# A change to a kernel

A Trainium2 kernel in raw Bass. Each change is traced through the code before it is run; then its result is given, and at the end why.

## The inputs

From the reference program:

~~~python
D_MODEL = 2048
BATCH = 1
SEQ = 256
DEPTH = 1
ATTN_WIDTH = D_MODEL // 2
ATTN_HEAD_DIM = 128
ATTN_HEADS = ATTN_WIDTH // ATTN_HEAD_DIM
DILATED_BRANCHES = ((128, 1), (512, 4), (2048, 16))
ROPE_THETA = 500000.0
ROPE_DIM = ATTN_HEAD_DIM // 4
HG_WIDTH = D_MODEL - ATTN_WIDTH
HG_EXPAND = 128
HG_HEADS = HG_WIDTH // HG_EXPAND
HG_CHUNK = 64
MIX_WIDTH = ATTN_WIDTH + HG_WIDTH
IN_COLS = 3 * ATTN_WIDTH + 4 * HG_WIDTH
D_FF = 4 * D_MODEL
N_MOD = 6
EPS = 1e-6
N_MIXERS = 3
SB_HEADS = 16
SB_HEAD_DIM = D_MODEL // SB_HEADS
SB_WIDTH = SB_HEADS * SB_HEAD_DIM
Q_BLOCK = 128
GM_CHUNK = 128
GM_GROUPS = 16
GM_WIDTH = D_MODEL
GM_GROUP_DIM = GM_WIDTH // GM_GROUPS
SSD_INNER = 2 * D_MODEL
SSD_HEAD_DIM = 64
SSD_HEADS = SSD_INNER // SSD_HEAD_DIM
SSD_GROUPS = 8
SSD_HPG = SSD_HEADS // SSD_GROUPS
SSD_STATE = 128
SSD_CONV = 4
SSD_CHUNK = 128
SSD_CONV_DIM = SSD_INNER + 2 * SSD_GROUPS * SSD_STATE
SSD_PROJ = SSD_INNER + SSD_CONV_DIM + SSD_HEADS
def setup_inputs(seed=0):
    out = dict(first_inputs(seed))
    for name, value in second_inputs(seed + 1).items():
        if name != "x":
            out[name + "_2"] = value
    return out
def setup_inputs(seed=0):
    import zlib
    import numpy as np
    out = dict(_drawn_inputs(seed))
    spreads = {}
    factors = {'norm1_w': 4.108,
     'q_norm_w': 8.0,
     'k_norm_w': 8.0,
     'attn_out_norm_w': 4.353,
     'hg_lb_logits': 6.899,
     'hg_norm_w': 6.569,
     'norm_mix_g_2': 4.396,
     'norm_mlp_g_2': 3.654,
     'sb_q_norm_g_2': 8.0,
     'sb_k_norm_g_2': 8.0}
    for name, (base, spread) in spreads.items():
        noise = np.random.default_rng([zlib.crc32(name.encode()), seed]).standard_normal(out[name].shape)
        drawn = base * np.exp(spread * noise) if base else spread * noise
        out[name] = __import__('jax').numpy.asarray(drawn.astype(out[name].dtype))
    for name, factor in factors.items():
        out[name] = (out[name] * factor).astype(out[name].dtype)
    return out
~~~

## The kernel

This version passes the check below. Parts that the changes do not touch are left out, as marked.

~~~python
from contextlib import ExitStack
import concourse.bass as bass
import numpy as np
from concourse import mybir
F32 = mybir.dt.float32
F32R = mybir.dt.float32r
I32 = mybir.dt.int32
U8 = mybir.dt.uint8
ALU = mybir.AluOpType
ACT = mybir.ActivationFunctionType
AX_X = mybir.AxisListType.X
P = 128
S, D = 256, 2048
T = S // P
KT = D // P
NC_ = 512
CH = 4
HD = 128
GH = NC_ // HD
AW = D // 2
HW = D - AW
NU = 4 * D // NC_
EPS = 1e-6
HALF = HD // 8
THETA = 500000.0
NEG = -1e30
SCALE = float(HD) ** -0.5
HG_GROUPS, AT_GROUPS, SB_GROUPS = HW // NC_, AW // NC_, D // NC_
PROJ0 = 0
OUT0 = PROJ0 + 4 * HG_GROUPS + 3 * AT_GROUPS
MLP0 = OUT0 + D // NC_
QKV0 = MLP0 + 2 * NU
WO0 = QKV0 + 3 * SB_GROUPS
# ... lines 34 to 36 left out
RB = {"attn_out": (0, 8), "hgw": (8, 1), "lb": (9, 16), "nmix": (25, 16), "nmlp": (41, 16), "c": (57, 16)}
NRB = 73
SHIFT1, SCALE1, GATE1, SHIFT2, SCALE2, GATE2 = range(6)
# ... lines 40 to 54 left out
WIDE, NARROW, TAIL = (6, 7, 4, 5, 2, 3), (6, 7), (2, 3, 7, 4, 5)
EARLY1, LATE1 = (4, 5, 6, 7), (0, 1, 2, 3)
EARLY4, LATE4 = (0, 1, 2, 3, 4, 5), (6, 7)
ALL = tuple(range(KT // 2))
# ... lines 59 to 64 left out
def build(nc, a, out):
    ctx = ExitStack()
    with ctx:
        def sb(name, shape, dt=F32, c=ctx):
            return c.enter_context(nc.sbuf_tensor(name, shape, dt))
        def sem(name):
            return ctx.enter_context(nc.semaphore(name))
        X = sb("X", [P, T, D])
        to_line_a = sb("to_line_a", [P, 96])
        A_hi, A_lo = sb("A_hi", [P, KT, S], F32R), sb("A_lo", [P, KT, S], F32R)
# ... lines 75 to 82 left out
        colA, colB = sb("colA", [P, P]), sb("colB", [P, NRB])
        mod = sb("mod", [P, 6, KT])
        g1, g2, gmix, zero_c, one_c = (sb(n, [P, KT]) for n in ("g1", "g2", "gmix", "zero_c", "one_c"))
# ... lines 86 to 97 left out
        MIX = sb("MIX", [P, T, D], c=over)
        QN, KN, VN, GN = (sb(n, [P, T, NC_], c=over) for n in ("QN", "KN", "VN", "GN"))
        qT, bT, kT, E0 = (sb(n, [P, GH, S], c=over) for n in ("qT", "bT", "kT", "E0"))
# ... lines 101 to 103 left out
        MS = sb("MS", [P, 2, D], c=start)
        ada_raw = sb("ada_raw", [P, CH, D], c=start)
        start.close()
        H_hi, H_lo = sb("H_hi", [P, 2, CH, S], F32R), sb("H_lo", [P, 2, CH, S], F32R)
        ACC = sb("ACC", [P, T, D])
        RE, SQ = sb("RE", [P, T, NC_]), sb("SQ", [P, T, NC_])
        gate_w = sb("gate_w", [P, 2, D])
        SEL = sb("SEL", [P, 7 * 32])
        ada_ring = X[:, :, :].rearrange("p t (h n) -> p (t h) n", n=2 * NC_)
        DT = ada_acc[:, 1, :, :]
# ... lines 114 to 116 left out
        E1 = MIX[:, 0, 0:D // 2].rearrange("p (h s) -> p h s", h=GH)
        QK = MIX[:, 1, 0:D // 2].rearrange("p (h s) -> p h s", h=GH)
        PS = ctx.enter_context(nc.psum_tensor("PS", [P, 8, NC_], F32))
        params_in, bcast_in, x_in = sem("params_in"), sem("bcast_in"), sem("x_in")
        sbw_in = sem("sbw_in")
        raw_in = [sem(f"raw_in{j}") for j in range(CH)]
        hi_rdy, lo_rdy, chunk_done = sem("hi_rdy"), sem("lo_rdy"), sem("chunk_done")
        pool_const, dve_const, act_const, pe_const = (sem(n) for n in ("pool_const", "dve_const", "act_const", "pe_const"))
        ada_in = [sem(f"ada_in{j}") for j in range(CH)]
        ada_used, ada_sum, arg_rdy = sem("ada_used"), sem("ada_sum"), sem("arg_rdy")
        ring_in = [sem(f"ring_in{j}") for j in range(CH)]
        parts_rdy = sem("parts_rdy")
        gate_w_in, gate_w_used = [sem(f"gate_w_in{i}") for i in range(2)], sem("gate_w_used")
# ... lines 130 to 136 stand in the diff
        q_sig, f_rdy, g_sig = (sem(n) for n in ("q_sig", "f_rdy", "g_sig"))
        hg_tr, lv_rdy, lv_mm, lv_cp = (sem(n) for n in ("hg_tr", "lv_rdy", "lv_mm", "lv_cp"))
        o_mm, o_sq, o_out = sem("o_mm"), sem("o_sq"), sem("o_out")
        sq_act, n_rdy, n_tr = sem("sq_act"), sem("n_rdy"), sem("n_tr")
        s_mm, s_max, p_exp, p_rdy, pT_mm, pT_rdy, pv_mm, pv_out = (
            sem(n) for n in ("s_mm", "s_max", "p_exp", "p_rdy", "pT_mm", "pT_rdy", "pv_mm", "pv_out"))
        stored = sem("stored")
        pairs = (0, 2, 4)
        def bank(i, lo=0, hi=NC_):
            return PS[:, i, lo:hi]
        def heads_t(tile, i):
            return tile[:, 2 * i:2 * i + 2, :].rearrange("p h s -> p (h s)")
        def split_hi(act, B, j):
            act.wait_ge(raw_in[j], 16 * (B + 1))
            if not isinstance(B, int) or B >= 1:
                act.wait_ge(chunk_done, 4 * (B - 1) + j + 1)
            act.activation(w_hi[:, j, :, :], raw[:, j, :, :], ACT.Copy).then_inc(hi_rdy, 1)
        def split_lo(dve, B, j):
            dve.wait_ge(hi_rdy, 4 * B + j + 1)
            dve.tensor_tensor(w_lo[:, j, :, :], raw[:, j, :, :], w_hi[:, j, :, :].bitcast(F32),
                              ALU.subtract).then_inc(lo_rdy, 1)
        def chunk(pe, B, j, pair, hi, lo, start, stop):
            pe.wait_ge(lo_rdy, 4 * B + j + 1)
            for t in range(T):
                for k in range(CH):
                    h, l = hi(k, t), lo(k, t)
                    first, last = start and k == 0, stop and k == CH - 1
                    pe.matmul(bank(pair + t), h, w_hi[:, j, k, :], start=first, stop=False)
# ... lines 165 to 167 left out
        def square_chunk(pe, B0, order, pos, take):
            b, k = order[pos]
            mine = [x for x, (b_, _) in enumerate(order) if b_ == b]
            if pos == mine[0]:
                take(b % 3)
            chunk(pe, B0 + pos // CH, pos % CH, pairs[b % 3], lambda i, t: A_hi[:, CH * k + i, P * t:P * t + P],
                  lambda i, t: A_lo[:, CH * k + i, P * t:P * t + P], pos == mine[0], pos == mine[-1])
        def last_of(order, b):
            return max(x for x, (b_, _) in enumerate(order) if b_ == b) + 1
        def a_chunk(pe, B, j, pair, turned=None):
            if turned is not None:
                pe.wait_ge(a_lo, KT // 2 * turned + 2 * (j + 1))
            chunk(pe, B, j, pair, lambda k, t: A_hi[:, CH * j + k, P * t:P * t + P],
                  lambda k, t: A_lo[:, CH * j + k, P * t:P * t + P], j == 0, j == CH - 1)
        def turn_pe(pe, n, src, steps=ALL, first=0, banks=WIDE):
            for pos, i in enumerate(steps):
# ... lines 184 to 190 stand in the diff
                mm.then_inc(a_tr, 1)
        def block_steps(b):
            return {"steps": (2 * b, 2 * b + 1), "first": 2 * b}
        def normalise(act, src, dst, c):
            for t in range(T):
# ... lines 196 to 202 stand in the diff
                    normalise(act, *norm, c)
# ... lines 204 to 237 stand in the diff
                self.base, self.n = 0, 0
        jobs = Jobs()
        def rsqrt(dve, w, mul, add, meanwhile=None):
            dve.drain()
            dve.tensor_scalar(ssq[:, 0:w], ssq[:, 0:w], mul, add, ALU.mult, ALU.add).then_inc(sum_rdy, 1)
            jobs.n += 1
# ... lines 244 to 248 left out
        def _(sp):
            pa, pb = setup[:, 0:P], setup[:, P:2 * P]
            rows = [(pa, RA["b_ada"], a["b_ada"]), (pa, RA["norm1"], a["norm1_w"]), (pa, RA["norm2"], a["norm2_w"]),
                    (pb, RB["attn_out"], a["attn_out_norm_w"]), (pb, RB["hgw"], a["hg_norm_w"]),
                    (pb, RB["lb"], a["hg_lb_logits"]), (pb, RB["nmix"], a["norm_mix_g_2"]),
                    (pb, RB["nmlp"], a["norm_mlp_g_2"]), (pb, RB["c"], a["c"])]
            for tile, (r0, n), src in rows:
                sp.dma_start(tile[r0:r0 + n, :], src.rearrange("a (r p) -> (a r) p", p=P)).then_inc(params_in, 16)
# ... lines 257 to 261 left out
            sp.dma_start(X[:, :, :], a["x"].rearrange("a (t p) d -> p (a t) d", p=P)).then_inc(x_in, 16)
# ... lines 263 to 267 left out
            def load(B, j, src):
                if isinstance(B, int) and B == 0 and j == 2:
                    sp.wait_ge(a_tr, KT // 2)
                if not isinstance(B, int) or B >= 1:
                    sp.wait_ge(lo_rdy, 4 * (B - 1) + j + 1)
                sp.dma_start(raw[:, j, :, :], src).then_inc(raw_in[j], 16)
# ... lines 274 to 286 left out
            def square(B0, w, order, ada):
                v = w.rearrange("a (j k p) (b n) -> p (a j) k b n", j=CH, p=P, n=NC_)
                for pos, (b, k) in enumerate(order):
# ... lines 290 to 294 left out
                    if ada and pos == 2 * CH - 1:
# ... lines 296 to 299 left out
                        sp.dma_start(X[:, :, :], a["x"].rearrange("a (t p) d -> p (a t) d", p=P)).then_inc(x_in, 16)
            def mlp(M, w1, w2, gates):
# ... lines 302 to 315 left out
                first = KT // 2 + 1 if gates else 0
# ... lines 317 to 344 left out
            for b in range(D // NC_):
                cols = slice(NC_ * b, NC_ * b + NC_)
                sp.wait_ge(acc_read, 4 * 2 * NU + 2 * 2 - 3 + b)
                sp.dma_start(out[:, :, cols].rearrange("a (t p) n -> p (a t) n", p=P), X[:, :, cols]).then_inc(stored, 16)
# ... lines 349 to 361 left out
        def _(pool):
            def const(ins):
                ins.then_inc(pool_const, 1)
# ... lines 365 to 371 left out
            for f in range(HALF):
                ins = pool.memset(invf[:, f:f + 1], float(np.float32(THETA ** (-2.0 * f / (2 * HALF)))))
# ... lines 374 to 398 left out
            pool.wait_ge(a_tr, 3 * KT // 2)
            for t in range(T):
                pool.memset(ACC[:, t, :], 0.0).then_inc(acc_read, 1)
            for b in range(D // NC_):
# ... lines 403 to 407 left out
                pool.drain()
                pool.tensor_tensor(X[:, :, cols], X[:, :, cols], ACC[:, :, cols], ALU.add).then_inc(x_block, 1)
# ... lines 410 to 412 left out
        def _(act):
            act.wait_ge(dve_const, 1)
            act.activation(sc[:, :], colB[:, RB["c"][0]:NRB], ACT.Sigmoid).then_inc(act_const, 1)
# ... lines 416 to 419 left out
            act.activation(cos[:, :, :], ang, ACT.Sin, scale=0.5).then_inc(act_const, 1)
            def hg_own(g, B0, s):
# ... lines 422 to 435 left out
                if s == 12:
# ... lines 437 to 439 left out
                    act.activation(VN[:, :, :], PS[:, 0:2, :], ACT.Copy).then_inc(pair_read[0], 1)
            def hg_stage(g, B0, s):
                if s == 0:
# ... lines 443 to 445 left out
                    act.activation(GN[:, :, :], PS[:, 2:4, :], ACT.Sigmoid).then_inc(g_sig, 1)
# ... lines 447 to 449 left out
            def from_pair(dst, p, func, by_row):
                if not by_row:
                    return act.activation(dst[:, :, :], PS[:, 2 * p:2 * p + 2, :], func)
                for t in range(T):
                    ins = act.activation(dst[:, t, :], bank(2 * p + t), func, scale=row_r[:, t:t + 1])
                return ins
            def at_own(n, B0, s, by_row=False):
# ... lines 457 to 474 left out
                if s == 11:
                    act.wait_ge(n_tr, 2 * n + 2)
                    for i in range(2):
                        c = act.activation(heads_t(kT, i), bank(2 + i), ACT.Copy, scale=wk_b[:, 0:1] if by_row else 1.0)
# ... lines 479 to 481 left out
            def at_stage(n, B0, s, stick):
                if s == 0:
# ... lines 484 to 488 left out
                    from_pair(VN, 2, ACT.Copy, stick).then_inc(pair_read[2], 1)
                if s >= 2 and s % 2 == 0 and s <= 2 * GH:
                    h = s // 2 - 1
                    if stick:
                        act.wait_ge(s_mm, 4 * n + h + 1)
                        act.activation(E0f[:, 0:384], bank(6, 0, 384), ACT.Abs)
                        act.drain()
                        act.activation(E0f[:, 0:384], E0f[:, 0:384], ACT.Exp, scale=-1.0)
                        act.drain()
                        act.activation(E0f[:, 0:384], E0f[:, 0:384], ACT.Ln, bias=one_c[:, 0:1]).then_inc(p_exp, 1)
                    else:
                        act.wait_ge(s_max, 4 * n + h + 1)
                        act.wait_ge(pT_mm, 4 * n + h)
                        act.activation(E0f[:, 384:512], E0f[:, 0:128], ACT.Exp, bias=nmx[:, 0:1])
                        act.activation(E0f[:, 512:768], E0f[:, 128:384], ACT.Exp, bias=nmx[:, 1:2]).then_inc(p_exp, 1)
                if s >= 3 and s % 2 == 1 and s <= 2 * GH + 1:
                    h = (s - 3) // 2
                    if stick:
                        act.wait_ge(arg_rdy, 4 * (n - AT_GROUPS) + h + 1)
                        act.activation(AMf[:, 0:384], AMf[:, 0:384], ACT.Exp).then_inc(pT_rdy, 1)
                    else:
                        act.wait_ge(pT_mm, 4 * n + h + 1)
                        act.activation(AMf[:, 0:384], bank(7, 0, 384), ACT.Copy).then_inc(pT_rdy, 1)
# ... lines 512 to 518 stand in the diff
            for i, (kind, idx, B0, nb) in enumerate(groups):
                for s in range(CH * nb):
                    if i:
                        pk, pi, pB, _ = groups[i - 1]
# ... lines 523 to 540 stand in the diff
                gate(b, b, (QN, KN)[b // 2][:, b % 2, :])
                if b == 1:
                    split_hi(act, OUT0 + 2, 3)
            for B in (OUT0 + 3, OUT0 + 4):
                for j in range(CH):
                    split_hi(act, B, j)
            def mlp(m, M):
                def relu(B, U, pair):
# ... lines 549 to 553 left out
                    else:
                        for t in range(T):
                            ins = act.activation(RE[:, t, :], bank(pair + t), ACT.Relu, scale=rstd[:, t:t + 1])
                        ins.then_inc(relu_rdy, 1)
                def up(B, U):
                    for j in range(CH):
                        split_hi(act, B + 1, j)
                    relu(B, U, 0)
                def turn(U, par):
                    act.wait_ge(h_tr, U + 1)
                    act.activation(H_hi[:, par, :, :].rearrange("p k s -> p (k s)"), PS[:, 6:8, :],
                                   ACT.Copy).then_inc(h_hi, 1)
                def down(B, U, par, end=False):
                    for j in range(CH):
                        if not end:
                            split_hi(act, B + 1, j)
                        if j == 1 and par is not None:
                            turn(U + 1, par)
                for j in range(CH):
                    split_hi(act, M + 1, j)
# ... lines 574 to 576 left out
                for j in range(CH):
                    split_hi(act, M + 2, j)
                    if j == 1:
                        turn(NU * m, 0)
                relu(M + 1, NU * m + 1, 0)
                down(M + 2, NU * m, 1)
                with act.Fori(0, NU // 2 - 1) as i:
# ... lines 584 to 600 stand in the diff
                    if not first:
                        at_stage(AT_GROUPS + g - 1, B0 - 3, s, True)
                    at_own(AT_GROUPS + g, B0, s, True)
                    split_hi(act, B0 + s // CH + 1, s % CH)
# ... lines 605 to 617 stand in the diff
            d = dve.drain
            def root(junk):
                for t in range(T):
                    dve.tensor_tensor_reduce(junk[:, t, :], X[:, t, :], X[:, t, :], 1.0, 0.0, ALU.mult, ALU.add,
                                             ssq[:, t:t + 1])
                rsqrt(dve, T, 1.0 / D, EPS)
            rtf = rt[:, :, :].rearrange("p i n -> p (i n)")
            def block_squares(b, ready=0):
                if ready:
                    dve.wait_ge(x_block, ready)
                for t in range(T):
                    xs = X[:, t, NC_ * b:NC_ * (b + 1)]
                    d()
                    dve.tensor_tensor_reduce(rtf, xs, xs, 1.0, 0.0, ALU.mult, ALU.add, ssq_blocks[:, b, t:t + 1])
            def root_of_blocks():
                d()
                dve.tensor_reduce(ssq[:, 0:T], ssq_blocks[:, :, :].rearrange("p b t -> p t b"), AX_X, ALU.add)
# ... lines 635 to 640 left out
            dve.tensor_copy(colB[:, :], bank(6, P, P + NRB)).then_inc(dve_const, 1)
            d()
            l0 = RB["lb"][0]
            dve.tensor_tensor(lbt[:, 16:24], colB[:, l0:l0 + 8], colB[:, l0 + 8:l0 + 16], ALU.max)
            d()
            dve.tensor_tensor(lbt[:, 0:8], colB[:, l0:l0 + 8], lbt[:, 16:24], ALU.subtract)
            dve.tensor_tensor(lbt[:, 8:16], colB[:, l0 + 8:l0 + 16], lbt[:, 16:24], ALU.subtract).then_inc(dve_const, 1)
# ... lines 648 to 690 left out
            dve.tensor_tensor(sc[:, :], sc[:, :], colB[:, RB["c"][0]:NRB], ALU.mult)
            dve.tensor_tensor(lbt[:, 16:24], lbt[:, 0:8], lbt[:, 8:16], ALU.add)
            dve.tensor_copy(gmix[:, 0:8], colB[:, 0:8])
            dve.tensor_scalar(gmix[:, 8:16], one_c[:, 0:8], colB[:, 8:9], None, ALU.mult)
# ... lines 695 to 697 left out
            dve.tensor_scalar(cos[:, :, :], cos[:, :, :], -2.0, 1.0, ALU.mult, ALU.add)
# ... lines 699 to 704 left out
            for h in range(2):
                for k in range(KT):
                    sl = ada_raw[:, k % CH, :]
                    dve.wait_ge(ada_in[k % CH], 16 * (h * (KT // CH) + k // CH + 1))
                    if k == 0:
                        ins = dve.tensor_scalar(MS[:, h, :], sl, sc[:, k:k + 1], None, ALU.mult)
                    else:
                        ins = dve.scalar_tensor_tensor(out=MS[:, h, :], in0=sl, scalar=sc[:, k:k + 1],
                                                       in1=MS[:, h, :], op0=ALU.mult, op1=ALU.add)
                    ins.then_inc(ada_used, 1)
                    dve.wait_ge(ada_used, CH + KT * h + k + 1)
            def modulation(sec0, sec1):
                n = KT * (sec1 - sec0)
                dve.tensor_tensor(mod[:, sec0:sec1, :].rearrange("p s k -> p (s k)"), bank(6, 0, n),
                                  colA[:, KT * sec0:KT * sec1], ALU.add).then_inc(mod_rdy, 1)
            def scale(g_, sec, nm):
# ... lines 721 to 727 stand in the diff
            def ada_collect(n, acc):
                d()
                dve.transpose(rtf, acc)
                d()
                ins = dve.tensor_reduce(ada_part[:, n, :], rtf.rearrange("p (b c) -> p b c", c=32), AX_X, ALU.add)
                if n in (ADA_EARLY - 1, ADA_BLOCKS - 1):
                    ins.then_inc(parts_rdy, 1)
                d()
            def ada_sums(q):
                k, acc = q % KT, ada_acc[:, q // KT % 2, :, :].rearrange("p c n -> p (c n)")
                dve.wait_ge(ring_in[q % CH], 16 * (q // CH + 1))
                if k == 0:
                    ins = dve.tensor_scalar(acc, ada_ring[:, q % CH, :], sc[:, k:k + 1], None, ALU.mult)
                else:
                    dve.wait_ge(ring_used, q)
                    ins = dve.scalar_tensor_tensor(out=acc, in0=ada_ring[:, q % CH, :], scalar=sc[:, k:k + 1],
                                                   in1=acc, op0=ALU.mult, op1=ALU.add)
                ins.then_inc(ring_used, 1)
            def selector(Z):
# ... lines 747 to 749 left out
                dve.tensor_tensor(Z[:, 96:128], ident[:, 0:32], ident[:, 32:64], ALU.add)
                for c in (64, 96):
                    d()
                    ins = dve.tensor_tensor(Z[:, 96:128], Z[:, 96:128], ident[:, c:c + 32], ALU.add)
                ins.then_inc(sel_rdy, 1)
# ... lines 755 to 761 left out
            def hg_own(g, B0, s):
# ... lines 763 to 766 left out
                if s == 14:
# ... lines 768 to 770 left out
                    for h in range(GH):
                        hh = GH * g + h
                        ins = dve.tensor_scalar(E0[:, h, :], bank(h // 2, S * (h % 2), S * (h % 2) + S),
                                                lb1[:, hh:hh + 1], lb[:, hh:hh + 1], ALU.mult, ALU.add)
                    ins.then_inc(pair_read[0], 1)
                    d()
                    dve.tensor_scalar(kT[:, :, :], E0[:, :, :], -1.0, 1.0, ALU.mult, ALU.add).then_inc(f_rdy, 1)
# ... lines 778 to 794 left out
            def hg_stage(g, B0, s):
                if s == 1:
                    dve.wait_ge(g_sig, g + 1)
                    dve.tensor_tensor(GN[:, :, :], PS[:, 2:4, :], GN[:, :, :], ALU.mult).then_inc(pair_read[1], 1)
# ... lines 799 to 802 left out
                if 0 <= s - 1 < NLV:
# ... lines 804 to 808 left out
                    src = PS[:, b:b + 2, :].rearrange("p b (h s) -> p (b h) s", s=P)
# ... lines 810 to 814 left out
                    elif w >= 32:
                        for r in range(0, P, 2 * w):
                            ins = dve.tensor_copy(both[r:r + w, :, r + w:r + 2 * w], src[r:r + w, :, r + w:r + 2 * w])
                        ins.then_inc(lv_cp, 1)
                    else:
                        m = lv_mask[:, LEVELS.index(w), :].unsqueeze(1).to_broadcast([P, 2 * GH, P])
                        dve.copy_predicated(both, m, src).then_inc(lv_cp, 1)
                    d()
                if s == 11:
# ... lines 824 to 829 left out
                    dve.tensor_tensor(MIX[:, :, AW + NC_ * g:AW + NC_ * (g + 1)],
                                      E1.rearrange("p h s -> p (h s)").rearrange("p (t n) -> p t n", t=T),
                                      GN[:, :, :], ALU.mult).then_inc(o_out, 1)
            def head_norm(n, which, tile, b, w, scale2, rope, by_row, meanwhile):
# ... lines 834 to 840 left out
                ins = dve.tensor_tensor(wide(tile[:, :, :]), wide(PS[:, b:b + 2, :]),
                                        rstd[:, 0:8].unsqueeze(2).to_broadcast([P, 8, HD]), ALU.mult)
                if rope:
# ... lines 844 to 855 left out
                    for t in range(T):
# ... lines 857 to 859 left out
                        ins = dve.tensor_tensor(v[:, :, HALF:2 * HALF], r[2], r[3], ALU.add)
                ins.then_inc(n_rdy, 1)
# ... lines 862 to 871 left out
            def at_stage(n, s, stick, col):
                d()
                if s >= 4 and s % 2 == 0 and s <= 2 * GH + 2:
                    h = s // 2 - 2
                    dve.wait_ge(pv_mm, 4 * n + h + 1)
                    dst, src = MIX[:, :, col(h)], bank(7, 0, 2 * HD).rearrange("p (t d) -> p t d", t=T)
                    if stick:
                        dve.tensor_copy(dst, src).then_inc(pv_out, 1)
# ... lines 880 to 882 left out
                if s >= 2 and s % 2 == 0 and s <= 2 * GH:
                    h = s // 2 - 1
                    if stick:
# ... lines 886 to 888 left out
                        dve.scalar_tensor_tensor(out=AMf[:, 384:768], in0=bank(6, 0, 384), scalar=0.0,
                                                 in1=E0f[:, 0:384], op0=ALU.min, op1=ALU.subtract).then_inc(s_max, 1)
# ... lines 891 to 896 left out
                    else:
# ... lines 898 to 905 left out
                        for t, (c0, c1_) in enumerate(((0, 128), (128, 384))):
                            pp = E0f[:, 384 + c0:384 + c1_]
                            ins = dve.tensor_tensor_reduce(pp, pp, count[:, c0:c1_], 1.0, 0.0, ALU.mult, ALU.add,
                                                           l_[:, t:t + 1])
                        ins.then_inc(p_rdy, 1)
# ... lines 911 to 913 left out
                if stick and s >= 3 and s % 2 == 1 and s <= 2 * GH + 1:
                    h = (s - 3) // 2
                    dve.wait_ge(pT_mm, 4 * n + h + 1)
                    dve.tensor_tensor(AMf[:, 0:384], AMf[:, 384:768], bank(7, 0, 384), ALU.subtract).then_inc(arg_rdy, 1)
            turn_dve(dve, 0, g1, mod[:, SHIFT1, :], GN,
                     between={1: lambda: split_lo(dve, 0, 0), 4: lambda: split_lo(dve, 0, 1)})
# ... lines 920 to 923 left out
            for i, (kind, idx, B0, nb) in enumerate(groups):
                for s in range(CH * nb):
                    if i:
                        pk, pi, pB, _ = groups[i - 1]
                        if pk == "hg":
                            hg_stage(pi, pB, s)
                        else:
                            at_stage(pi, s, False, lambda h: slice(NC_ * pi + HD * h, NC_ * pi + HD * (h + 1)))
                    hg_own(idx, B0, s) if kind == "hg" else at_own(idx, B0, s, True)
                    if kind == "hg" or s not in (4, 8):
# ... lines 934 to 940 stand in the diff
                        split_lo(dve, B + 1 + (s - 3) // CH, (s - 3) % CH)
                    if turn == 1:
                        ada_slot(CH * OUT0 + s - 2)
                d()
            selector(SEL[:, :])
            tail(AT_GROUPS - 1, False, lambda h: slice(AW - NC_ + HD * h, AW - NC_ + HD * (h + 1)), 1, gmix, EARLY1,
                 TAIL, OUT0, CH)
            for t in range(T):
                d()
# ... lines 950 to 956 stand in the diff
            modulation(GATE1, SHIFT2)
            d()
            def gate_block(n, b, sec, dst):
                dve.tensor_tensor(dst.rearrange("p (k c) -> p k c", c=P), ident[:, :].unsqueeze(1).to_broadcast([P, 4, P]),
                                  mod[:, sec, 4 * b:4 * b + 4].unsqueeze(2).to_broadcast([P, 4, P]),
                                  ALU.mult).then_inc(gate_diag, 1)
            def out_block(b):
                dve.wait_ge(gate_rdy, b + 1)
                dve.wait_ge(x_in, 32)
                dve.wait_ge(chunk_done, CH * OUT0 + last_of(OUT_ORDER, b))
# ... lines 967 to 971 left out
                xs = X[:, :, NC_ * b:NC_ * (b + 1)]
                dve.tensor_tensor(xs, xs, VN[:, :, :], ALU.add)
                block_squares(b)
                d()
            for b in range(4):
                if b >= 2:
                    dve.wait_ge(gate_mm, b - 1)
                gate_block(b, b, GATE1, GN[:, b % 2, :])
                if b == 1:
                    for j in (2, 3):
                        split_lo(dve, OUT0 + 2, j)
            for j in range(CH):
                if j % 2 == 0:
                    out_block(j // 2)
                split_lo(dve, OUT0 + 3, j)
            dve.wait_ge(mod_mm, 2)
            modulation(SHIFT2, GATE2)
            scale(g2, SCALE2, "norm2")
# ... lines 990 to 993 left out
            def mlp(m, M, total):
                def square(U, pair):
# ... lines 996 to 999 left out
                    dve.tensor_tensor(SQ[:, :, :], other, RE[:, :, :], ALU.mult).then_inc(sq_rdy, 1)
                def gate_sum(pair, half):
# ... lines 1002 to 1005 left out
                    dve.scalar_tensor_tensor(out=acc, in0=gate_w[:, half, :], scalar=c, in1=acc,
                                             op0=ALU.mult, op1=ALU.add).then_inc(gate_w_used, 1)
# ... lines 1008 to 1013 left out
                def turn(U, par):
                    dve.wait_ge(h_hi, U + 1)
                    flat = "p k s -> p (k s)"
                    dve.tensor_tensor(H_lo[:, par, :, :].rearrange(flat), PS[:, 6:8, :],
                                      H_hi[:, par, :, :].rearrange(flat).bitcast(F32), ALU.subtract).then_inc(h_lo, 1)
                def down(B, U, par, pair=None):
                    for j in range(CH):
# ... lines 1021 to 1023 left out
                        dve.tensor_tensor(ac, ac, PS[:, b:b + 2, :], ALU.add).then_inc(acc_read, 1)
                        if j == 1 and par is not None:
                            turn(U + 1, par)
                        if pair is not None and j == 3:
# ... lines 1028 to 1031 left out
                for j in range(CH):
                    split_lo(dve, M + 2, j)
                    if j == 1:
                        turn(NU * m, 0)
# ... lines 1036 to 1047 left out
                with dve.Fori(turns, NU // 2 - 1) as i:
                    for e in range(2):
                        up(M + 3 + 4 * i + 2 * e, NU * m + 2 + 2 * i + e)
                        down(M + 4 + 4 * i + 2 * e, NU * m + 1 + 2 * i + e, e)
            root_of_blocks()
            turn_dve(dve, 2, g2, mod[:, SHIFT2, :], SQ)
# ... lines 1054 to 1060 stand in the diff
            modulation(GATE2, GATE2 + 1)
            d()
            gate_block(4, 0, GATE2, DG[:, 0, :])
            for b in range(4):
                cols = slice(NC_ * b, NC_ * (b + 1))
                if b < 3:
# ... lines 1067 to 1072 left out
                dve.tensor_tensor(ACC[:, :, cols], ACC[:, :, cols], PS[:, pb:pb + 2, :], ALU.add).then_inc(acc_read, 1)
# ... lines 1074 to 1087 left out
            def sb_group(g, first):
                B0 = QKV0 + 3 * g
                for s in range(12):
                    if not first:
                        at_stage(AT_GROUPS + g - 1, s, True, sb_cols(g - 1))
                    at_own(AT_GROUPS + g, B0, s, False)
                    if s not in (4, 8):
                        split_lo(dve, B0 + s // CH + 1, s % CH)
            sb_group(0, True)
            start_jobs = jobs.n
            with dve.Fori(1, SB_GROUPS) as g:
                jobs.base, jobs.n = start_jobs + 2 * (g - 1), 0
                sb_group(g, False)
# ... lines 1101 to 1113 stand in the diff
                    wo_block(j)
                    block_squares(j)
            for b in range(4):
                split_lo(dve, MLP1, b)
                if b == 2:
# ... lines 1119 to 1123 left out
            mlp(1, MLP1, X)
            for b in range(4):
                cols, pb = slice(NC_ * b, NC_ * (b + 1)), pairs[1 + b % 2]
                dve.wait_ge(chunk_done, 4 * (END - 1) + b + 1)
                dve.tensor_tensor(X[:, :, cols], X[:, :, cols], PS[:, pb:pb + 2, :], ALU.add).then_inc(acc_read, 1)
        @block.tensor
        def _(pe):
# ... lines 1131 to 1166 left out
            def hg_stage(g, s):
                if s < NLV:
                    l, b = s, level_bank(s)
                    if l == 0:
# ... lines 1171 to 1174 left out
                        else:
                            pe.wait_ge(a_lo, KT // 2)
# ... lines 1177 to 1208 left out
            def at_stage(n, s, stick):
                if s >= 1 and s % 2 == 1 and s <= 2 * GH - 1:
                    h = s // 2
                    if h == 0:
                        if isinstance(n, int) and n == 0:
                            pe.wait_ge(o_out, HG_GROUPS)
                        elif stick:
                            pe.wait_ge(a_lo, 4 * KT // 2)
# ... lines 1217 to 1249 left out
            def turn(n, src, **parts):
# ... lines 1251 to 1273 left out
            def tail(n, stick, turned, steps, B, order, early):
                for p in range(2):
                    pe.wait_ge(pair_read[p], used[p])
                at_stage(n, 1, stick)
                pe.wait_ge(pv_out, 4 * n)
                pe.wait_ge(pair_read[2], used[2])
                turn(turned, MIX, steps=steps, banks=TAIL)
                for s in range(2, 12):
                    if s - 2 < early:
                        pe.wait_ge(a_lo, KT // 2 * turned + min(len(steps), 2 * (s - 1)))
                        square_chunk(pe, B, order, s - 2, take)
                    at_stage(n, s, stick)
            tail(AT_GROUPS - 1, False, 1, EARLY1, OUT0, OUT_ORDER, OUT_EARLY)
# ... lines 1287 to 1291 left out
            pe.wait_ge(pv_out, 4 * AT_GROUPS)
            turn(1, MIX, steps=LATE1, first=len(EARLY1), banks=NARROW)
            for pos in range(OUT_EARLY, CH * 4):
                if pos == CH * 3 - 1:
                    pe.wait_ge(gate_rdy, 4)
                    pe.wait_ge(parts_rdy, 1)
                    mod_columns(D // NC_, ADA_EARLY, SEL[:, :])
                if pos < OUT_EARLY + 2:
# ... lines 1300 to 1306 stand in the diff
                    for b in (2 * (pos - OUT_EARLY - 1), 2 * (pos - OUT_EARLY) - 1):
                        gate_spread(b, b, GN[:, b % 2, :])
            def mlp(m, M):
                def up(B, U, turned=None, pair=0, turn_last=False):
                    if turned is None and not turn_last:
                        pe.wait_ge(sq_rdy, U)
# ... lines 1313 to 1318 left out
                def turn_unit(U):
# ... lines 1320 to 1322 left out
                    turn_group(SQ, 6).then_inc(h_tr, 1)
# ... lines 1324 to 1343 left out
                    for e in range(2):
                        up(M + 3 + 4 * i + 2 * e, NU * m + 2 + 2 * i + e)
                        down(M + 4 + 4 * i + 2 * e, NU * m + 1 + 2 * i + e, 1 - e, True)
                down(M + 2 * NU - 1, NU * m + NU - 1, 1, False, m == 0)
            def mix_turn(b):
                pe.wait_ge(x_block, b + 1)
# ... lines 1350 to 1356 stand in the diff
            def sb_group(base, g, first):
                B0, n = QKV0 + 3 * g, AT_GROUPS + g
                used[0], used[1], used[2] = base[0] + g, base[1] + g, base[2] + g
                for s in range(12):
# ... lines 1361 to 1367 stand in the diff
                    if not first:
                        if s == 1:
                            for p in range(2):
                                pe.wait_ge(pair_read[p], base[p] + g)
                        at_stage(n - 1, s, True)
                    at_own(n, s)
            base = list(used)
            sb_group(base, 0, True)
            with pe.Fori(1, SB_GROUPS) as g:
                sb_group(base, g, False)
            for p in range(3):
                used[p] = base[p] + SB_GROUPS
            tail(AT_GROUPS + SB_GROUPS - 1, True, 4, EARLY4, WO0, WO_ORDER, WO_EARLY)
            pe.wait_ge(pv_out, 4 * (AT_GROUPS + SB_GROUPS))
            turn(4, MIX, steps=LATE4, first=len(EARLY4), banks=NARROW)
            pe.wait_ge(a_lo, 5 * KT // 2)
# ... lines 1384 to 1390 stand in the diff
                if pos > CH * 3:
                    mlp_turn(pos - CH * 3 - 1)
            mlp(1, MLP1)
def level_bank(l):
    return 4 if l in (1, 3, 5) else 6
def proj_groups():
    g = [("hg", i, PROJ0 + 4 * i, 4) for i in range(HG_GROUPS)]
    return g + [("at", i, PROJ0 + 4 * HG_GROUPS + 3 * i, 3) for i in range(AT_GROUPS)]
def proj_columns():
    cols = [3 * AW + part * HW + g * NC_ for g in range(HG_GROUPS) for part in range(4)]
    return cols + [part * AW + g * NC_ for g in range(AT_GROUPS) for part in range(3)]
# ... lines 1402 to 1404 left out
def kernel(**inputs):
# ... lines 1406 to 1413 left out
    out = nc.dram_tensor("out_dram", (1, S, D), F32, kind="ExternalOutput").ap()
# ... lines 1415 to 1417 left out
~~~

## The check

Each version is built for the chip and then run in the instruction-level simulator with its race detector on. The run must end, and the outputs must be finite and agree with the reference within bounds. A version can fail by a data race, a semaphore race, a deadlock, NaN or inf, wrong values, a read of memory that it has not written, or a refusal by the build. The simulator fills memory that was never written with NaN and refuses most reads of bytes that still belong to an earlier tile.

## Change 1, to the kernel above

~~~diff
--- before.py
+++ after.py
@@ -130,7 +130,7 @@
         ring_used, sel_rdy, mod_mm, mod_rdy = (sem(n) for n in ("ring_used", "sel_rdy", "mod_mm", "mod_rdy"))
         sum_rdy, rstd_rdy = sem("sum_rdy"), sem("rstd_rdy")
         y_rdy, x_block, row_rdy = sem("y_rdy"), sem("x_block"), sem("row_rdy")
-        a_tr, a_aff, a_hi, a_lo = sem("a_tr"), sem("a_aff"), sem("a_hi"), sem("a_lo")
+        g_rdy, a_tr, a_hi, a_lo = sem("g_rdy"), sem("a_tr"), sem("a_hi"), sem("a_lo")
         pair_read = [sem(f"pair_read{i}") for i in range(3)]
         gate_diag, gate_mm, gate_rdy = sem("gate_diag"), sem("gate_mm"), sem("gate_rdy")
         relu_rdy, sq_rdy, h_tr, h_hi, h_lo, acc_read = (sem(n) for n in ("relu_rdy", "sq_rdy", "h_tr", "h_hi", "h_lo", "acc_read"))
@@ -184,7 +184,7 @@
                 if n in PIECES_BEFORE and pos % 2 == 0 and not (n == 1 and first == 0):
                     pe.wait_ge(y_rdy, PIECES_BEFORE[n] + pos // 2 + 1)
                 if pos >= len(banks):
-                    pe.wait_ge(a_aff, KT // 2 * n + first + pos - len(banks) + 1)
+                    pe.wait_ge(a_lo, KT // 2 * n + first + pos - len(banks) + 1)
                 for q in range(4):
                     kt, t = 2 * i + q // 2, q % 2
                     mm = pe.transpose(bank(banks[pos % len(banks)], P * q, P * q + P), src[:, t, kt * P:kt * P + P], ident[:, :])
@@ -196,7 +196,9 @@
                 cols = slice(NC_ * c, NC_ * c + NC_)
                 ins = act.activation(dst[:, t, cols], src[:, t, cols], ACT.Copy, scale=rstd[:, t:t + 1])
             ins.then_inc(y_rdy, 1)
-        def turn_act(act, n, tmp, steps=ALL, first=0, norm=None, between=None):
+        def columns(i, k):
+            return slice(S * k, S * k + S), slice(2 * i + k, 2 * i + k + 1)
+        def turn_act(act, n, g, s=None, tmp=None, steps=ALL, first=0, banks=WIDE, norm=None, between=None):
             if norm:
                 act.wait_ge(rstd_rdy, POWER_OF[n])
                 for c in (0, 1):
@@ -204,34 +206,38 @@
             for pos, i in enumerate(steps):
                 if norm and pos in (2, 4) and 2 * len(steps) == KT:
                     normalise(act, *norm, pos // 2 + 1)
-                act.wait_ge(a_aff, KT // 2 * n + first + pos + 1)
-                act.activation(A_hi[:, 2 * i:2 * i + 2, :].rearrange("p k s -> p (k s)"), tmp[:, pos % 2, :],
-                               ACT.Copy).then_inc(a_hi, 1)
+                act.wait_ge(a_tr, KT // 2 * n + first + pos + 1)
+                src, hi = bank(banks[pos % len(banks)]), A_hi[:, 2 * i:2 * i + 2, :].rearrange("p k s -> p (k s)")
+                if s is not None and pos >= 2:
+                    act.wait_ge(a_lo, KT // 2 * n + first + pos - 1)
+                for k in range(2):
+                    c, kt = columns(i, k)
+                    if s is None:
+                        ins = act.activation(hi[:, c], src[:, c], ACT.Copy, scale=g[:, kt])
+                    else:
+                        act.activation(tmp[:, pos % 2, c], src[:, c], ACT.Identity, bias=s[:, kt], scale=g[:, kt])
+                if s is not None:
+                    act.drain()
+                    ins = act.activation(hi, tmp[:, pos % 2, :], ACT.Copy)
+                ins.then_inc(a_hi, 1)
                 if between and pos in between:
                     between[pos]()
-        def turn_dve(dve, n, g, s, tmp, steps=ALL, first=0, banks=WIDE, between=None):
+        def turn_dve(dve, n, g, s=None, tmp=None, steps=ALL, first=0, banks=WIDE, between=None):
             dve.drain()
-            for pos in range(len(steps) + 1):
-                if pos < len(steps):
-                    i = steps[pos]
-                    dve.wait_ge(a_tr, KT // 2 * n + first + pos + 1)
-                    if pos >= 2:
-                        dve.wait_ge(a_lo, KT // 2 * n + first + pos - 1)
+            for pos, i in enumerate(steps):
+                dve.wait_ge(a_hi, KT // 2 * n + first + pos + 1)
+                src, hi, lo = (bank(banks[pos % len(banks)]), *(x[:, 2 * i:2 * i + 2, :].rearrange("p k s -> p (k s)")
+                                                              for x in (A_hi, A_lo)))
+                if s is None:
                     for k in range(2):
-                        kt = 2 * i + k
-                        ins = dve.tensor_scalar(tmp[:, pos % 2, S * k:S * k + S],
-                                                bank(banks[pos % len(banks)], S * k, S * k + S),
-                                                g[:, kt:kt + 1], s[:, kt:kt + 1], ALU.mult, ALU.add)
-                    ins.then_inc(a_aff, 1)
-                if pos:
-                    i = steps[pos - 1]
-                    dve.wait_ge(a_hi, KT // 2 * n + first + pos)
-                    flat = "p k s -> p (k s)"
-                    dve.tensor_tensor(A_lo[:, 2 * i:2 * i + 2, :].rearrange(flat), tmp[:, (pos - 1) % 2, :],
-                                      A_hi[:, 2 * i:2 * i + 2, :].rearrange(flat).bitcast(F32),
-                                      ALU.subtract).then_inc(a_lo, 1)
-                    if between and pos - 1 in between:
-                        between[pos - 1]()
+                        c, kt = columns(i, k)
+                        ins = dve.scalar_tensor_tensor(out=lo[:, c], in0=src[:, c], scalar=g[:, kt], in1=hi[:, c].bitcast(F32),
+                                                       op0=ALU.mult, op1=ALU.subtract)
+                else:
+                    ins = dve.tensor_tensor(lo, tmp[:, pos % 2, :], hi.bitcast(F32), ALU.subtract)
+                ins.then_inc(a_lo, 1)
+                if between and pos in between:
+                    between[pos]()
             dve.drain()
         class Jobs:
             def __init__(self):
@@ -512,7 +518,8 @@
             act.wait_ge(rstd_rdy, POWER_OF[0])
             for c in range(4):
                 normalise(act, X, Y0, c)
-            turn_act(act, 0, GN, between={1: lambda: split_hi(act, 0, 0), 4: lambda: split_hi(act, 0, 1)})
+            act.wait_ge(g_rdy, 1)
+            turn_act(act, 0, g1, mod[:, SHIFT1, :], GN, between={1: lambda: split_hi(act, 0, 0), 4: lambda: split_hi(act, 0, 1)})
             for j in (2, 3):
                 split_hi(act, 0, j)
             groups = proj_groups()
@@ -523,18 +530,18 @@
                         hg_stage(pi, pB, s) if pk == "hg" else at_stage(pi, pB, s, False)
                     (hg_own if kind == "hg" else at_own)(idx, B0, s)
                     split_hi(act, B0 + s // CH + 1, s % CH)
-            def tail(n, B0, stick, turn, steps, B, splits):
+            def tail(n, B0, stick, turn, g, steps, B, splits):
                 at_stage(n, B0, 0, stick)
-                turn_act(act, turn, GN, steps)
+                turn_act(act, turn, g, steps=steps, banks=TAIL)
                 for s in range(2, 12):
                     at_stage(n, B0, s, stick)
                     if 0 <= s - 3 < splits:
                         split_hi(act, B + 1 + (s - 3) // CH, (s - 3) % CH)
-            tail(AT_GROUPS - 1, OUT0 - 3, False, 1, EARLY1, OUT0, CH)
+            tail(AT_GROUPS - 1, OUT0 - 3, False, 1, gmix, EARLY1, OUT0, CH)
             def gate(n, b, dst):
                 act.wait_ge(gate_mm, n + 1)
                 act.activation(dst, bank(6 + b % 2), ACT.Copy).then_inc(gate_rdy, 1)
-            turn_act(act, 1, GN, LATE1, len(EARLY1), norm=(MIX, MIX))
+            turn_act(act, 1, gmix, steps=LATE1, first=len(EARLY1), banks=NARROW, norm=(MIX, MIX))
             for j in range(3):
                 split_hi(act, OUT0 + 2, j)
             for b in range(4):
@@ -584,17 +591,18 @@
                     for e in range(2):
                         up(M + 3 + 4 * i + 2 * e, NU * m + 2 + 2 * i + e)
                         down(M + 4 + 4 * i + 2 * e, NU * m + 1 + 2 * i + e, e)
-            turn_act(act, 2, SQ, norm=(X, ACC))
+            act.wait_ge(g_rdy, 2)
+            turn_act(act, 2, g2, mod[:, SHIFT2, :], SQ, norm=(X, ACC))
             mlp(0, MLP0)
             for b in range(4):
                 gate(4 + b, b, (SQ, RE)[b // 2][:, b % 2, :])
                 if b in (1, 2):
                     split_hi(act, QKV0, b - 1)
             for b in (0, 1):
-                turn_act(act, 3, DT, **block_steps(b))
+                turn_act(act, 3, colB[:, RB["nmix"][0]:RB["nmix"][0] + KT], banks=(6, 7) if b else (0, 1), **block_steps(b))
             for b in (2, 3):
                 split_hi(act, QKV0, b)
-                turn_act(act, 3, DT, **block_steps(b))
+                turn_act(act, 3, colB[:, RB["nmix"][0]:RB["nmix"][0] + KT], banks=(6, 7) if b else (0, 1), **block_steps(b))
             def sb_group(g, first):
                 B0 = QKV0 + 3 * g
                 for s in range(12):
@@ -605,13 +613,13 @@
             sb_group(0, True)
             with act.Fori(1, SB_GROUPS) as g:
                 sb_group(g, False)
-            tail(AT_GROUPS + SB_GROUPS - 1, WO0 - 3, True, 4, EARLY4, WO0, 2 * CH)
-            turn_act(act, 4, GN, LATE4, len(EARLY4))
+            tail(AT_GROUPS + SB_GROUPS - 1, WO0 - 3, True, 4, one_c, EARLY4, WO0, 2 * CH)
+            turn_act(act, 4, one_c, steps=LATE4, first=len(EARLY4), banks=NARROW)
             for j in range(CH):
                 split_hi(act, WO0 + 3, j)
             for b in range(4):
                 split_hi(act, MLP1, b)
-                turn_act(act, 5, SQ, **block_steps(b))
+                turn_act(act, 5, colB[:, RB["nmlp"][0]:RB["nmlp"][0] + KT], banks=NARROW, **block_steps(b))
             mlp(1, MLP1)
         @block.vector
         def _(dve):
@@ -721,7 +729,7 @@
                 r0 = RA[nm][0]
                 d()
                 dve.scalar_tensor_tensor(out=g_[:, :], in0=mod[:, sec, :], scalar=1.0, in1=colA[:, r0:r0 + KT],
-                                         op0=ALU.add, op1=ALU.mult)
+                                         op0=ALU.add, op1=ALU.mult).then_inc(g_rdy, 1)
             dve.wait_ge(ada_sum, 2)
             modulation(SHIFT1, GATE1)
             scale(g1, SCALE1, "norm1")
@@ -934,7 +942,7 @@
                         split_lo(dve, B0 + s // CH + 1, s % CH)
                     ada_slot(CH * B0 + s)
             def tail(n, stick, col, turn, g_, steps, banks, B, splits):
-                turn_dve(dve, turn, g_, zero_c, GN, steps, 0, banks)
+                turn_dve(dve, turn, g_, steps=steps, banks=banks)
                 for s in range(2, 12):
                     at_stage(n, s, stick, col)
                     if 0 <= s - 3 < splits:
@@ -950,7 +958,7 @@
                 dve.tensor_tensor_reduce(QN[:, :, :].rearrange("p t n -> p (t n)"), MIX[:, t, 0:AW], MIX[:, t, 0:AW],
                                          1.0, 0.0, ALU.mult, ALU.add, ssq[:, t:t + 1])
             rsqrt(dve, T, 1.0 / AW, EPS)
-            turn_dve(dve, 1, gmix, zero_c, GN, LATE1, len(EARLY1), NARROW)
+            turn_dve(dve, 1, gmix, steps=LATE1, first=len(EARLY1), banks=NARROW)
             for j in range(2):
                 split_lo(dve, OUT0 + 2, j)
             dve.wait_ge(mod_mm, 1)
@@ -1054,7 +1062,7 @@
             split_lo(dve, MLP0, 3)
             mlp(0, MLP0, ACC)
             def mix_steps(b):
-                turn_dve(dve, 3, colB[:, RB["nmix"][0]:RB["nmix"][0] + KT], zero_c, DT,
+                turn_dve(dve, 3, colB[:, RB["nmix"][0]:RB["nmix"][0] + KT],
                          banks=(6, 7) if b else (0, 1), **block_steps(b))
             d()
             dve.wait_ge(mod_mm, 3)
@@ -1101,13 +1109,13 @@
             jobs.base, jobs.n = 0, start_jobs + 2 * (SB_GROUPS - 1)
             d()
             tail(AT_GROUPS + SB_GROUPS - 1, True, sb_cols(SB_GROUPS - 1), 4, one_c, EARLY4, TAIL, WO0, 2 * CH)
-            turn_dve(dve, 4, one_c, zero_c, GN, LATE4, len(EARLY4), NARROW)
+            turn_dve(dve, 4, one_c, steps=LATE4, first=len(EARLY4), banks=NARROW)
             def wo_block(b):
                 dve.wait_ge(chunk_done, CH * WO0 + last_of(WO_ORDER, b))
                 xs, p = X[:, :, NC_ * b:NC_ * (b + 1)], b % 3
                 dve.tensor_tensor(xs, xs, PS[:, 2 * p:2 * p + 2, :], ALU.add).then_inc(pair_read[p], 1)
             def mlp_steps(b):
-                turn_dve(dve, 5, colB[:, RB["nmlp"][0]:RB["nmlp"][0] + KT], zero_c, SQ, banks=NARROW, **block_steps(b))
+                turn_dve(dve, 5, colB[:, RB["nmlp"][0]:RB["nmlp"][0] + KT], banks=NARROW, **block_steps(b))
             for j in range(CH):
                 split_lo(dve, WO0 + 3, j)
                 if j < 3:
@@ -1300,7 +1308,7 @@
                     pe.wait_ge(a_lo, KT // 2 + len(EARLY1) + 2 * (pos - OUT_EARLY + 1))
                 square_chunk(pe, OUT0, OUT_ORDER, pos, take)
                 if pos == OUT_EARLY:
-                    pe.wait_ge(a_aff, 2 * KT // 2)
+                    pe.wait_ge(a_lo, 2 * KT // 2)
                     mod_columns(0, D // NC_, SEL[:, :])
                 if pos in (OUT_EARLY + 1, OUT_EARLY + 2):
                     pe.wait_ge(mod_rdy, 2)
@@ -1350,7 +1358,7 @@
                 if b == 1:
                     pe.wait_ge(gate_rdy, 8)
                 if b > 1:
-                    pe.wait_ge(a_aff, 3 * KT // 2 + 2 * b)
+                    pe.wait_ge(a_lo, 3 * KT // 2 + 2 * b)
                 turn(3, X, banks=(6, 7) if b else (0, 1), **block_steps(b))
             turn(2, ACC)
             mlp(0, MLP0)
@@ -1361,7 +1369,7 @@
                     if s % CH == 0:
                         take(s // CH)
                     if first and s == 0:
-                        pe.wait_ge(a_aff, 3 * KT // 2 + 2)
+                        pe.wait_ge(a_lo, 3 * KT // 2 + 2)
                     a_chunk(pe, B0 + s // CH, s % CH, pairs[s // CH], 3 if first and s < CH else None)
                     if first and s < 2:
                         mix_turn(s + 2)
@@ -1384,7 +1392,7 @@
             def mlp_turn(b):
                 pe.wait_ge(pair_read[b % 3], used[b % 3] - (b == 0))
                 if b:
-                    pe.wait_ge(a_aff, 5 * KT // 2 + 2 * b)
+                    pe.wait_ge(a_lo, 5 * KT // 2 + 2 * b)
                 turn(5, X, banks=NARROW, **block_steps(b))
             for pos in range(WO_EARLY, CH * 4):
                 square_chunk(pe, WO0, WO_ORDER, pos, take)
~~~

### Trace

1. The diff, in order.
- Semaphores: `a_aff` goes, `g_rdy` comes.
- `turn_pe`: bank reuse now waits on `a_lo`.
- `turn_act`: waits `a_tr`, reads the PSUM banks and applies the affine. With `s` it goes through `tmp`; without it, straight to `A_hi`.
- `turn_dve`: waits `a_hi`, writes `A_lo` from PSUM or from `tmp`.
- ACT callers: new `g`, `s`, `tmp` and banks for turns 0 to 5, plus `g_rdy` waits 1 and 2.
- `scale` increments `g_rdy`.
- DVE callers lose `zero_c` and GN/DT/SQ, except turns 0 and 2.
- Four further PE waits move from `a_aff` to `a_lo`.

2. Operands. The direct branch gives `scale=g[:, kt]`, a [P,1] slice, to ACT.Copy; the code already does this with `rstd[:, t:t + 1]`. The Trainium skill's ScalarE page gives `func(scale * in + bias)` with per-partition pointers, so Identity with bias and scale is legal. The DVE op has one PSUM tensor input, `src`, and one SBUF input, `hi`, within the PSUM page's limit of one. Slices run 0:256 and 256:512 in a 512-wide bank; for i=7, kt is 14 and 15, inside 16 columns. Both engines use the same banks: `TAIL` in the tails, `NARROW` for the late parts and turn 5, (0,1)/(6,7) for turn 3, and the default `WIDE` for turns 0 and 2.

3. Values, direct branch: hi = round(g·x), lo = g·x − hi. This equals the old split with s=0. With `s`: tmp = g·x+s, hi = tmp rounded, lo = tmp − hi. Nothing is lost.

4. Is tmp complete before ACT reads it back? `act.drain()` stands between the two Identity writes and the Copy. DVE reads `tmp` after `a_hi`, which the Copy raises after that drain. Slot reuse: pos 2 of turn 0 waits `a_lo` 1, so DVE has read slot 0; pos 7 waits 6, which frees slot 1 from pos 5. In turn 2, pos 2 waits 17. The slots are closed.

5. Direct branch: only the k=1 activation increments `a_hi`, while DVE and PE read both halves. ACT's queue is strict FIFO per the PSUM page. That page alone does not state completion of the first at the second's increment, but an engine-attached update fires on its own instruction's completion, and the passing `normalise` and `from_pair` signal two writes by the last one in the same engine. The two halves do not overlap, and there is no read-back on ACT. The residual concern is small.

6. Who writes `g` before ACT reads it? For g1, `scale` drains after `modulation`, then raises `g_rdy` to 1; ACT waits for 1 and thereby also gets mod[SHIFT1]. For g2 it waits for 2, which likewise covers SHIFT2. `gmix` is written by DVE before the ada loops, hence before the drain in the first `scale`; ACT's wait for 1 covers it. `colB` was copied and signalled by `dve_const`, which ACT waited on. `one_c` is read by DVE before that same `scale`, and ACT already uses it as the Ln bias.

7. Can `g_rdy` deadlock? Wait 1: DVE needs `ada_sum` 2 and the earlier set-up; nothing visible needs ACT's turn 0. Wait 2: ACT has already issued splits OUT0+3 and OUT0+4. DVE reaches `scale(g2...)` after `out_block`, `split_lo` of OUT0+3 and `mod_mm` 2. PE supplies `mod_mm` 2 after gate_rdy 4 and parts_rdy, both before ACT's turn 2. OUT0+4's split needs chunk_done of OUT0+3, served by those DVE splits. The normalise for turn 2 was already held behind the rsqrt after this point. No cycle shows.

8. Bank reuse in `turn_pe`. WIDE, pos 6 of turn 0: waits `a_lo` 1, so bank 6 has been read by ACT (and, in the direct branch, by DVE). TAIL, EARLY4 pos 5 returns to bank 2 and waits `a_lo` 33, the first step of turn 4. NARROW, LATE1 pos 2 waits 8+4+2−2+1=13, freeing bank 6. `a_lo` follows `a_hi` for the same step, so it implies both readers are done.

9. Can ACT and DVE meet in one bank? DVE reads step p after `a_hi` p+1, while ACT may move to p+1, another bank. To return to the same bank ACT needs the `a_tr` of a transpose that itself waited for `a_lo`. The PSUM page's collision rule is met.

10. Does the removed `a_aff` wait expose bank 7 in the tails? ACT can now leave `turn_act` with DVE still reading. EARLY4 banks: 2,3,7,4,5,2. At s=2 PE waits only `a_lo` 34, while bank 7 holds step 3. A PE write of bank 7 for head 0 would be exposed if it followed ACT's `p_exp` alone. In softmax, ACT's stage waits `s_max`, which DVE raises after its whole `turn_dve`. In the stick branch `p_exp` needs only `s_mm`; PE's wait before bank 7 is left out. The printed DVE stage makes `AMf[:, 384:768]` at s=2 after `turn_dve`, with further lines left out before PE's result is consumed. That unseen wait cannot be charged as a fault; from s=3 PE waits for 36, which covers bank 7.

11. Pair banks in the tails: square chunks at s=2,3,4 wait for 2, 4, then 6 steps of `a_lo`, unchanged from the passing text. Banks 4 and 5 are steps 4 and 5, bank 2 is step 6. The new ACT reads precede those same `a_lo` counts.

12. Block turns. Turn 3: b=0 uses 0,1 and PE waits `a_lo` 26 before QKV; b=2 waits 28, i.e. block 1 done with 6,7; b=3 waits 30. At sb s=0, chunk 0 needs 26 anyway and `mix_turn(2)` needs, of `a_lo`, only block 1, which ACT serves before its later split. Turn 5: PE has waited 40, then b=1 waits 42, b=3 waits 46. The chain PE→ACT→DVE→PE has no back edge.

13. OUT tail: at `OUT_EARLY` PE waits `a_lo` 16 before mod_columns into bank 6. All eight transposes were issued before it, LATE1 needs no later PE work, and rstd comes from DVE's sums. It drains.

14. WAR on `A_hi`: ACT now writes on `a_tr`. The old `a_aff` itself rested on `a_tr`, and matmuls complete in program order, so prior readers of those rows are done. `A_lo` follows `a_hi`.

15. New writer of GN and SQ: ACT instead of DVE. GN may overlie start-time tiles; the g_rdy wait places ACT after DVE's reads of ada_raw and after `ada_sum`. SQ's first use in turn 2 follows `g_rdy` 2, and DVE's own later writes follow its reads. ACT's sigmoid into GN needs matmuls that waited for all of `a_lo`.

16. Forecast: no printed line yields a certain fault. The riskiest new access is DVE's second read of the transposed bank after ACT's, closed by PE waiting `a_lo`. The weak point is the unseen stick wait for bank 7. A pass is expected.

Verdict before the run: it passes the check (chance of passing: 83 in 100).

### Result

The version passed the check. It also gave the right result on a Trainium2 chip.

## Why change 1 passed

A near version failed with a data race:

~~~text
RaceCondition: Single-core race (core 0)
READ(g1) without proper synchronization with prior op WRITE(g1) which is DVE instruction #88, but this READ is only synchronized with DVE instructions through #87.
Prior Instruction I-2567 : DVE TensorScalarPtr out=[dt.float32@g1_set:[[16, 128], [1, 16]]] in=[dt.float32@mod_set+16:[[96, 128], [1, 16]], 1, dt.float32@colA_set+96:[[128, 128], [1, 16]]] op0=AluOpType.add reverse0=False op1=AluOpType.mult reverse1=False apply_transpose=False is_tensor_scalar_addr=False is_scalar_tensor_tensor=True is_tensor_tensor_scan=False negate_second_output=False 
[cut]
~~~

From that version to this one:

~~~diff
--- before.py
+++ after.py
@@ -131,5 +131,5 @@
         sum_rdy, rstd_rdy = sem("sum_rdy"), sem("rstd_rdy")
         y_rdy, x_block, row_rdy = sem("y_rdy"), sem("x_block"), sem("row_rdy")
-        a_tr, a_hi, a_lo = sem("a_tr"), sem("a_hi"), sem("a_lo")
+        g_rdy, a_tr, a_hi, a_lo = sem("g_rdy"), sem("a_tr"), sem("a_hi"), sem("a_lo")
         pair_read = [sem(f"pair_read{i}") for i in range(3)]
         gate_diag, gate_mm, gate_rdy = sem("gate_diag"), sem("gate_mm"), sem("gate_rdy")
@@ -519,4 +519,5 @@
             for c in range(4):
                 normalise(act, X, Y0, c)
+            act.wait_ge(g_rdy, 1)
             turn_act(act, 0, g1, mod[:, SHIFT1, :], GN, between={1: lambda: split_hi(act, 0, 0), 4: lambda: split_hi(act, 0, 1)})
             for j in (2, 3):
@@ -591,4 +592,5 @@
                         up(M + 3 + 4 * i + 2 * e, NU * m + 2 + 2 * i + e)
                         down(M + 4 + 4 * i + 2 * e, NU * m + 1 + 2 * i + e, e)
+            act.wait_ge(g_rdy, 2)
             turn_act(act, 2, g2, mod[:, SHIFT2, :], SQ, norm=(X, ACC))
             mlp(0, MLP0)
@@ -728,5 +730,5 @@
                 d()
                 dve.scalar_tensor_tensor(out=g_[:, :], in0=mod[:, sec, :], scalar=1.0, in1=colA[:, r0:r0 + KT],
-                                         op0=ALU.add, op1=ALU.mult)
+                                         op0=ALU.add, op1=ALU.mult).then_inc(g_rdy, 1)
             dve.wait_ge(ada_sum, 2)
             modulation(SHIFT1, GATE1)
~~~

The change moves the affine step from DVE to ACT. In the original, DVE wrote `g1` in `scale` and read it itself after the `dve.drain()` that opens `turn_dve`, and ACT only waited on `a_aff`. Now ACT reads `g=g1` and `mod[:, SHIFT1, :]`, and its `act.wait_ge(a_tr, ...)` orders it with PE, not with DVE's `scale`.

The near version shows this. Its message names the write as a DVE TensorScalarPtr with `g1_set` as output and `mod_set+16` and `colA_set+96` as inputs, which is `scale(g1, SCALE1, "norm1")`. The READ was ordered only through DVE #87, one short of #88. The reader is not named; it is likely ACT's Identity activation in turn 0.

This version adds `.then_inc(g_rdy, 1)` to that op and `act.wait_ge(g_rdy, 1)` before turn 0. The `d()` in `scale` stands between `modulation` and the increment, so the wait also covers `mod`. `scale(g2, ...)` makes the second increment, and `act.wait_ge(g_rdy, 2)` stands before turn 2; leaving out only that wait was not run.

The deciding rule, from the message and the code, is that a read on another engine must be ordered by a semaphore raised by the producing op or by a later compute op or drain of its engine, directly or through other engines. The Trainium skill's architecture page says engines synchronize only through semaphores. Bank reuse rests on PE waiting `a_lo`, which follows the readers.

The trace in hindsight. The forecast was right. Step 6 decided it: it asks who writes `g` before ACT reads it and closes on `g_rdy` 1 and 2. Step 11 is false where it says "wait for 2, 4, then 6 steps" for the tails: for EARLY1, `min(len(steps), 2 * (s - 1))` gives 2, 4, 4, and no sixth step exists. Step 16 names DVE's second bank read as riskiest, while the near version's fault is the `g1` read. Step 5 rests partly on passing precedent and step 10 on left-out waits before bank 7. The clean run settles both for the checker, and the chip result was right. Step 6 also could not see the left-out lines after the `gmix` writes.

To carry over. When a computation moves to another engine, list every small operand it reads, such as a scale or bias, and find the semaphore wait that covers the op that writes each one; a drain that ordered writer and reader on the old engine does not order the new one.
